# Re-planned down projection: new order of seven- and eight-product pairs, one pair's weight sums formed in place, and re-timed forming of sums and activation forms

A Trainium2 kernel in Tile, reviewed for correctness before it was run.

## The reference

~~~python
import jax, jax.numpy as jnp
from jax import lax
import numpy as np
D_MODEL = 2048
BATCH = 1
SEQ = 256
DEPTH = 1
HEAD_DIM = 128
N_FOX = 6
N_SB = 6
N_MEM = 4
N_MEM_TOK = 256
D_FF = 5632
CONV_W = 3
BLOCK_Q = 128
N_BRANCH = 3
EPS = 1e-6
FOX_W = N_FOX * HEAD_DIM
SB_W = N_SB * HEAD_DIM
MEM_W = N_MEM * HEAD_DIM
IN_COLS = 3 * FOX_W + N_FOX + 3 * SB_W + MEM_W + N_BRANCH * D_MODEL
kernel_name = 'fox_stickbreak_memory_gated_hybrid'
def rms_norm(t, g):
    tf = t.astype(jnp.float32)
    y = tf * lax.rsqrt(jnp.mean(tf * tf, axis=-1, keepdims=True) + EPS)
    return (y * g.astype(jnp.float32)).astype(t.dtype)
def split_heads(t, n):
    b, s, _ = t.shape
    return t.reshape(b, s, n, HEAD_DIM).transpose(0, 2, 1, 3)
def merge_heads(t):
    b, h, s, d = t.shape
    return t.transpose(0, 2, 1, 3).reshape(b, s, h * d)
def to_blocks(t):
    b, h, s = t.shape[:3]
    nb = s // BLOCK_Q
    t = t.reshape((b, h, nb, BLOCK_Q) + t.shape[3:])
    return jnp.moveaxis(t, 2, 0)
def from_blocks(t):
    nb, b, h, q, d = t.shape
    return jnp.moveaxis(t, 0, 2).reshape(b, h, nb * q, d)
def forgetting_attention(q, k, v, log_f):
    s_len = q.shape[2]
    scale = HEAD_DIM ** -0.5
    c = jnp.cumsum(log_f, axis=-1)
    key_pos = jnp.arange(s_len)
    def block(args):
        q_blk, c_blk, i = args
        q_pos = i * BLOCK_Q + jnp.arange(BLOCK_Q)
        s = jnp.einsum('bhqd,bhkd->bhqk', q_blk, k).astype(jnp.float32) * scale
        s = s + c_blk[..., :, None] - c[..., None, :]
        s = jnp.where(key_pos[None, :] <= q_pos[:, None], s, -jnp.inf)
        p = jax.nn.softmax(s, axis=-1)
        return jnp.einsum('bhqk,bhkd->bhqd', p.astype(v.dtype), v)
    nb = s_len // BLOCK_Q
    out = lax.map(block, (to_blocks(q), to_blocks(c), jnp.arange(nb)))
    return from_blocks(out)
def stick_breaking_attention(q, k, v):
    s_len = q.shape[2]
    scale = HEAD_DIM ** -0.5
    key_pos = jnp.arange(s_len)
    def block(args):
        q_blk, i = args
        q_pos = i * BLOCK_Q + jnp.arange(BLOCK_Q)
        z = jnp.einsum('bhqd,bhkd->bhqk', q_blk, k).astype(jnp.float32) * scale
        before = key_pos[None, :] < q_pos[:, None]
        log_beta = jax.nn.log_sigmoid(z)
        log_1m = jnp.where(before, log_beta - z, 0.0)
        log_remain = lax.cumsum(log_1m, axis=log_1m.ndim - 1, reverse=True) - log_1m
        a = jnp.where(before, jnp.exp(log_beta + log_remain), 0.0)
        return jnp.einsum('bhqk,bhkd->bhqd', a.astype(v.dtype), v)
    nb = s_len // BLOCK_Q
    out = lax.map(block, (to_blocks(q), jnp.arange(nb)))
    return from_blocks(out)
def memory_attention(q, k, v):
    s = jnp.einsum('bhqd,bhmd->bhqm', q, k).astype(jnp.float32) * (HEAD_DIM ** -0.5)
    p = jax.nn.softmax(s, axis=-1)
    return jnp.einsum('bhqm,bhmd->bhqd', p.astype(v.dtype), v)
def causal_depthwise_conv(u, w, b):
    c = u.shape[-1]
    y = lax.conv_general_dilated(u, w[:, None, :], window_strides=(1,),
                                 padding=[(CONV_W - 1, 0)],
                                 dimension_numbers=('NWC', 'WIO', 'NWC'),
                                 feature_group_count=c)
    return y + b
def setup_inputs(seed: int = 0) -> dict:
    key = jax.random.key(seed)
    ks = jax.random.split(key, 24)
    f32 = jnp.float32
    nrm = lambda k, shape, fan_in: jax.random.normal(k, shape, f32) * (fan_in ** -0.5)
    gain = lambda k, shape: 1.0 + 0.05 * jax.random.normal(k, shape, f32)
    x = jax.random.normal(ks[0], (BATCH, SEQ, D_MODEL), f32)
    mem = jax.random.normal(ks[1], (BATCH, N_MEM_TOK, D_MODEL), f32)
    b_forget = (jnp.linspace(1.0, 6.0, N_FOX, dtype=f32)[None, :]
                + 0.1 * jax.random.normal(ks[4], (DEPTH, N_FOX), f32))
    return {
        'x': x,
        'mem': mem,
        'g_mix': gain(ks[2], (DEPTH, D_MODEL)),
        'w_in': nrm(ks[3], (DEPTH, D_MODEL, IN_COLS), D_MODEL),
        'b_forget': b_forget,
        'g_q_fox': gain(ks[5], (DEPTH, HEAD_DIM)),
        'g_k_fox': gain(ks[6], (DEPTH, HEAD_DIM)),
        'g_mem': gain(ks[7], (DEPTH, D_MODEL)),
        'w_mem_kv': nrm(ks[8], (DEPTH, D_MODEL, 2 * MEM_W), D_MODEL),
        'g_q_mem': gain(ks[9], (DEPTH, HEAD_DIM)),
        'g_k_mem': gain(ks[10], (DEPTH, HEAD_DIM)),
        'w_br_fox': nrm(ks[11], (DEPTH, FOX_W, D_MODEL), FOX_W),
        'w_br_sb': nrm(ks[12], (DEPTH, SB_W, D_MODEL), SB_W),
        'w_br_mem': nrm(ks[13], (DEPTH, MEM_W, D_MODEL), MEM_W),
        'b_gate': 0.01 * jax.random.normal(ks[14], (DEPTH, N_BRANCH, D_MODEL), f32),
        'w_out': nrm(ks[15], (DEPTH, D_MODEL, D_MODEL), D_MODEL),
        'g_ffn': gain(ks[16], (DEPTH, D_MODEL)),
        'w_up': nrm(ks[17], (DEPTH, D_MODEL, 2 * D_FF), D_MODEL),
        'conv_w': nrm(ks[18], (DEPTH, CONV_W, 2 * D_FF), CONV_W),
        'conv_b': 0.01 * jax.random.normal(ks[19], (DEPTH, 2 * D_FF), f32),
        'w_down': nrm(ks[20], (DEPTH, D_FF, D_MODEL), D_FF),
    }
def reference(x, mem, g_mix, w_in, b_forget, g_q_fox, g_k_fox, g_mem, w_mem_kv,
              g_q_mem, g_k_mem, w_br_fox, w_br_sb, w_br_mem, b_gate, w_out,
              g_ffn, w_up, conv_w, conv_b, w_down):
    b, s, _ = x.shape
    cuts = np.cumsum([FOX_W, FOX_W, FOX_W, N_FOX, SB_W, SB_W, SB_W, MEM_W]).tolist()
    for l in range(DEPTH):
        h = rms_norm(x, g_mix[l])
        proj = h @ w_in[l]
        fq, fk, fv, f_logit, sq, sk, sv, mq, gates = jnp.split(proj, cuts, axis=-1)
        qa = rms_norm(split_heads(fq, N_FOX), g_q_fox[l])
        ka = rms_norm(split_heads(fk, N_FOX), g_k_fox[l])
        va = split_heads(fv, N_FOX)
        log_f = jax.nn.log_sigmoid(f_logit.astype(jnp.float32) + b_forget[l].astype(jnp.float32))
        o_fox = merge_heads(forgetting_attention(qa, ka, va, log_f.transpose(0, 2, 1)))
        o_sb = merge_heads(stick_breaking_attention(split_heads(sq, N_SB), split_heads(sk, N_SB),
                                                    split_heads(sv, N_SB)))
        mkv = rms_norm(mem, g_mem[l]) @ w_mem_kv[l]
        mk, mv = jnp.split(mkv, 2, axis=-1)
        qm = rms_norm(split_heads(mq, N_MEM), g_q_mem[l])
        km = rms_norm(split_heads(mk, N_MEM), g_k_mem[l])
        o_mem = merge_heads(memory_attention(qm, km, split_heads(mv, N_MEM)))
        g = jax.nn.sigmoid(gates.reshape(b, s, N_BRANCH, D_MODEL) + b_gate[l])
        merged = (g[:, :, 0] * (o_fox @ w_br_fox[l])
                  + g[:, :, 1] * (o_sb @ w_br_sb[l])
                  + g[:, :, 2] * (o_mem @ w_br_mem[l]))
        x = x + merged @ w_out[l]
        h2 = rms_norm(x, g_ffn[l])
        u = causal_depthwise_conv(h2 @ w_up[l], conv_w[l], conv_b[l])
        u_gate, u_val = jnp.split(u, 2, axis=-1)
        x = x + (jax.nn.silu(u_gate) * u_val) @ w_down[l]
    return x
_drawn_inputs = setup_inputs
def setup_inputs(seed=0):
    import zlib
    import numpy as np
    out = dict(_drawn_inputs(seed))
    spreads = {}
    factors = {'g_q_fox': 6.513,
     'g_k_fox': 7.273,
     'g_mem': 8.0,
     'g_q_mem': 8.0,
     'g_k_mem': 8.0,
     'b_gate': 8.0,
     'conv_b': 29.339,
     'g_ffn': 5.923}
    for name, (base, spread) in spreads.items():
        noise = np.random.default_rng([zlib.crc32(name.encode()), seed]).standard_normal(out[name].shape)
        drawn = base * np.exp(spread * noise) if base else spread * noise
        out[name] = __import__('jax').numpy.asarray(drawn.astype(out[name].dtype))
    for name, factor in factors.items():
        out[name] = (out[name] * factor).astype(out[name].dtype)
    return out
~~~

## The kernel before

This version passed the check below.

Parts that the change does not touch are left out, as marked.

~~~python
from collections import deque
from contextlib import ExitStack
import concourse.bass as bass
import concourse.tile as tile
from concourse import mybir
from concourse.masks import make_identity
from concourse._compat import with_exitstack
F32 = mybir.dt.float32
F32R = mybir.dt.float32r
AF = mybir.ActivationFunctionType
ALU = mybir.AluOpType
AX = mybir.AxisListType
P = 128
S = 256
NT = S // P
D = 2048
KT = D // P
HD = 128
N_FOX, N_SB, N_MEM = 6, 6, 4
FOX_W, SB_W, MEM_W = N_FOX * HD, N_SB * HD, N_MEM * HD
D_FF = 5632
FT = D_FF // P
EPS = 1e-6
SCALE = HD ** -0.5
NEG = -3.0e38
C_LOGIT = 3 * FOX_W
C_SB = C_LOGIT + N_FOX
C_MQ = C_SB + 3 * SB_W
C_GATE = C_MQ + MEM_W
PIECE = 1024
WBUFS = 4
SBUFS = 4
BLOCKS = 14
WINDOW = 2
PLANS = ("eeeee" + "se" + "sse" + "ssse" + "sse" + "ss" + "eee", "e" + "ssse" * 4 + "sssee")
FORM_AHEAD = (13.0, 6.0, 3.0)
ALL_FOUR = {(0, p) for p in (2, 4, 5, 7, 9)} | {(1, p) for p in range(15) if p % 3}
AHEAD = 2
GATE_PLANS = (("e" * 8, "essessee", "essessee"), ("eeesssee", "essessee", "essessee"))
GATE_SEVENS = 4
EARLY = (
    (0, 1, 1), (0, 1, 3), (0, 2, 1), (0, 2, 3), (1, 0, 1), (1, 0, 2), (1, 1, 1), (1, 1, 3), (1, 2, 1), (1, 2, 3),
    (0, 3, 1), (0, 3, 2), (1, 3, 0), (1, 3, 1), (1, 3, 2),
)
EARLY_AT = (4, 9, 14, 20, 26, 32, 38, 50, 56, 62, 68, 74, 80, 92, 94)
OUT_PLANS = ("eeesssee", "eessseee")
OUT_SEVENS = 3
NSEVEN = tuple(plan.count("s") for plan in PLANS)
@with_exitstack
# ... lines 50 to 74 left out
):
    nc = tc.nc
    nc.scalar.preload_act_table_set("natural_log_exp_and_others")
    cst = ctx.enter_context(tc.tile_pool(name="cst", bufs=1))
    wp = ctx.enter_context(tc.tile_pool(name="wp", bufs=WBUFS))
    xt_pool = ctx.enter_context(tc.tile_pool(name="xt_pool", bufs=1))
    sm = ctx.enter_context(tc.tile_pool(name="sm", bufs=4))
    idle = cst.tile([P, 384], mybir.dt.bfloat16, name="idle")
    nc.vector.memset(idle, 0.0)
    sm_pad = sm.tile([P, 160], F32, tag="pad", bufs=1, name="sm_pad")
    nc.gpsimd.memset(sm_pad, 0.0)
    ppx = ctx.enter_context(ExitStack())
    pp = ppx.enter_context(tc.tile_pool(name="pp", bufs=8, space=bass.MemoryType.PSUM))
    xrs = ctx.enter_context(ExitStack())
    xrp = xrs.enter_context(tc.tile_pool(name="xrp", bufs=1, side="right", reuse_waits="tile"))
    dram = ctx.enter_context(tc.tile_pool(name="dram", bufs=1, space=bass.MemoryType.DRAM))
    pp2 = []
    def bank(name):
        if pp2:
            return two_banks(name)[:, 0]
        return pp.tile([P, 512], F32, tag="bank", name=name)
# ... lines 96 to 102 left out
    def later(gen):
        waiting.append(gen)
    def tick():
        if not pinned[0]:
            more_sums()
        while waiting and len(active) < window[0]:
            active.append([waiting.popleft(), 0])
        for a in list(active):
            if a[1] > 0:
                a[1] -= 1
                continue
            try:
                a[1] = next(a[0]) or 0
            except StopIteration:
                active.remove(a)
    issued = set()
    extras, early, since = [], list(EARLY), [0]
    def more_sums():
        since[0] += 1
        if since[0] in EARLY_AT:
            extras.append([early_sum(*early.pop(0)), 0])
        for a in list(extras):
            if a[1] > 0:
                a[1] -= 1
                continue
            try:
                a[1] = next(a[0]) or 0
            except StopIteration:
                extras.remove(a)
    def until(*names):
        while not issued.issuperset(names):
            yield
    def finish():
        while waiting or active:
            tick()
    pinned, in_order = [True], [False]
# ... lines 139 to 141 left out
    def piece(src, a, n, name):
        raw = wp.tile([P, PIECE], F32, tag="raw", name=f"raw_{name}")
        hi = wp.tile([P, PIECE], F32R, tag="hi", bufs=SBUFS, name=f"hi_{name}")
        lo = wp.tile([P, PIECE], F32R, tag="lo", bufs=SBUFS, name=f"lo_{name}")
        m = a * n
        load = nc.sync.dma_start(raw[:, :m].rearrange("p (a n) -> p a n", a=a), src)
        if pinned[0] or in_order[0]:
            tc.keep_in_program_order(load)
        pin(nc.scalar.copy(hi[:, :m], raw[:, :m]))
# ... lines 151 to 155 left out
    def passes(o, xk, t, wh, wl, first, last):
# ... lines 157 to 160 left out
        nc.tensor.matmul(o, lhsT=xh, rhs=wl, start=False, stop=last)
    def product(x_of, w, nk, n0, n, name):
        ps = [bank(f"{name}_{t}") for t in range(NT)]
        wv = w.rearrange("(k p) n -> p k n", p=P)
        for k in range(0, nk, 2):
            a = min(2, nk - k)
            wh, wl = piece(wv[:, k : k + a, n0 : n0 + n], a, n, f"{name}_{k}")
            order = [(j, t) for j in range(a) for t in range(NT)]
            if k + a == nk:
# ... lines 170 to 177 left out
    def transposed(dst, src, g, k, name, between=None):
# ... lines 179 to 194 left out
        if between:
            low(0)
            between()
            high(1)
        else:
            high(1)
            low(0)
        low(1)
    ident = cst.tile([P, P], F32, name="ident")
    make_identity(nc, ident)
    xres = xrp.tile([P, NT, D], F32, name="xres")
    xv = x[0].rearrange("(t p) d -> p t d", p=P)
    mv = mem[0].rearrange("(t p) d -> p t d", p=P)
    memres = xt_pool.tile([P, NT, D], F32, tag="xt", name="memres")
    def load_rows(q, srcs, name):
        n = sum(r for _, r in srcs)
        rows = cst.tile([n, P], F32, name=f"rows_{name}")
# ... lines 212 to 226 left out
    bfor = cst.tile([P, N_FOX], F32, name="bfor")
    ones = cst.tile([P, P], F32, name="ones")
    nc.gpsimd.memset(ones, 1.0)
    upto = cst.tile([P, P], F32, name="upto")
# ... lines 231 to 233 left out
    after = cst.tile([P, P], F32, name="after")
# ... lines 235 to 237 left out
    qscale = cst.tile([P, 1], F32, name="qscale")
    nc.vector.memset(qscale, SCALE)
    keep_busy(7)
    gmem_c = cst.tile([P, KT], F32, name="gmem_c")
    to_columns(rows_mem, gmem_c, "mem")
    gmix_c = cst.tile([P, 2 * KT + 4], F32, name="gmix_c")
# ... lines 244 to 246 left out
    gh = cst.tile([P, 4], F32, name="gh")
    taps = cst.tile([P, 4, 2 * FT], F32, name="taps")
# ... lines 249 to 267 left out
    def rsqrt_mean(dst, ss, n, count, name):
        a = sm.tile([P, 16], F32, tag="nwa", name=f"nwa_{name}")
        t = sm.tile([P, 16], F32, tag="nwt", name=f"nwt_{name}")
        y = sm.tile([P, 16], F32, tag="nwy", name=f"nwy_{name}")
        a, t, y = a[:, :n], t[:, :n], y[:, :n]
        nc.vector.tensor_scalar(a, ss, 1.0 / count, EPS, ALU.mult, ALU.add)
        nc.scalar.activation(t, a, AF.Ln)
        nc.scalar.activation(y, t, AF.Exp, scale=-0.5)
# ... lines 276 to 278 left out
    def square_part(ss, src, n, name):
        for t in range(NT):
            junk = sm.tile([P, 512], F32, tag="junk", bufs=2, name=f"junk_{name}_{t}_{n}")
            tc.keep_in_program_order(
                nc.scalar.activation(
                    junk, src[:, t, n * 512 : (n + 1) * 512], AF.Square, accum_out=ss[:, t, n : n + 1]
                )
            )
    def row_rstd(dst, ss, name):
        tot = sm.tile([P, NT], F32, tag="tot", name=f"tot_{name}")
        nc.vector.tensor_reduce(tot, ss, AX.X, ALU.add)
        rsqrt_mean(dst, tot, NT, D, name)
    rstd = cst.tile([P, NT], F32, name="rstd")
    rstd_m = cst.tile([P, NT], F32, name="rstd_m")
    rstd_f = cst.tile([P, NT], F32, name="rstd_f")
    ssm = cst.tile([P, NT, 4], F32, name="ssm")
    ssx = cst.tile([P, NT, 4], F32, name="ssx")
    ssf = cst.tile([P, NT, 4], F32, name="ssf")
    mix = ctx.enter_context(ExitStack())
    op = mix.enter_context(tc.tile_pool(name="op", bufs=1))
    bp = mix.enter_context(tc.tile_pool(name="bp", bufs=BLOCKS))
    gp = mix.enter_context(tc.tile_pool(name="gp", bufs=4))
    def block(name, dt=F32):
        return bp.tile([P, 1024], dt, tag="blk", name=name)
# ... lines 303 to 305 left out
    def early_sum(nn, b, p):
        name = f"{nn}_{b}_{p}"
        w, c0 = (wv_in, C_GATE + b * D + nn * PIECE) if b < 3 else (wv_out, nn * PIECE)
        r = [block(f"r{j}_{name}") for j in range(2)]
        for j in range(2):
# ... lines 311 to 321 left out
        sums_of[nn, b, p] = [dram.tile([P, PIECE], F32, name=f"T{j}_{name}") for j in range(2)]
# ... lines 323 to 336 left out
    def norm_heads(ps, rs, name):
        y = plain_heads(ps, rs, name)
        ss = sm.tile([P, NT * 4], F32, tag="hss", name=f"hss_{name}")
        for t in range(NT):
            sq = sm.tile([P, 512], F32, tag="junk", bufs=2, name=f"sq_{name}_{t}")
            nc.scalar.activation(sq, y[:, t], AF.Square)
            nc.vector.tensor_reduce(
                ss[:, t * 4 : (t + 1) * 4], sq.rearrange("p (h d) -> p h d", h=4), AX.X, ALU.add
            )
        r = sm.tile([P, NT * 4], F32, tag="hr", name=f"hr_{name}")
        rsqrt_mean(r, ss, NT * 4, HD, name)
        for t in range(NT):
            yt = y[:, t].rearrange("p (h d) -> p h d", h=4)
# ... lines 350 to 353 left out
    def heads_T(y, dst, gs, delay, name):
        yield delay
        for pr in range(2):
# ... lines 357 to 364 left out
            if gs[pr] is None:
                nc.vector.tensor_copy(out_v, ps)
            else:
                nc.vector.tensor_scalar(out_v, ps, gs[pr], None, ALU.mult)
            if pr == 0:
                yield
        issued.add(name)
    memT = op.tile([P, KT, 2 * S], F32R, tag="ot", name="memT")
# ... lines 373 to 398 left out
    for k in range(KT):
# ... lines 400 to 410 left out
        elif 6 <= k < 14:
            x_piece(2 * (k - 6))
        kv_part(k, 0, *kvp.pop((k, 0)))
        if k == 3:
            later(constants())
# ... lines 416 to 419 left out
        if k == 9:
            row_rstd(rstd_m, ssm, "m")
            xT = xt_pool.tile([P, KT, 2 * S], F32R, tag="xt", name="xT")
        if k >= 9:
            transposed(xT, xres, gmix, 2 * (k - 9), "xT")
        kv_part(k, 1, *kvp.pop((k, 1)))
        tick()
    pinned[0] = False
# ... lines 428 to 437 left out
    oT = op.tile([P, N_FOX + N_SB + N_MEM, 2 * S], F32R, tag="ot", name="oT")
    def softmax_rows(dst, src, name):
        nm = sm.tile([P, 1], F32, tag="nm", name=f"nm_{name}")
        nc.vector.tensor_reduce(nm, src, AX.X, ALU.max, negate=True)
        rs = sm.tile([P, 1], F32, tag="rs", name=f"rs_{name}")
# ... lines 443 to 456 left out
    gxp = gx.enter_context(tc.tile_pool(name="gx", bufs=1, side="right", reuse_waits="tile"))
    rbc = cst.tile([P, S], F32, name="rbc")
    nrstd = cst.tile([P, NT], F32, name="nrstd")
    FS3, FS1, FS2, FS4 = range(4)
    xf = [gxp.tile([P, 4, 2, P], F32R, name=f"xf{p}") for p in range(GATE_SEVENS)]
    def x_forms(p):
        flat = xT[:, 2 * p : 2 * p + 3].rearrange("p k s -> p (k s)").bitcast(F32)
        v = flat[:, :1024].rearrange("p (k l t q) -> p k l t q", k=2, l=2, t=NT)
        d = sm.tile([P, 512], F32, tag="junk", bufs=2, name=f"xd_{p}").rearrange("p (f l q) -> p f l q", f=2, l=2)
# ... lines 466 to 524 left out
    fl = cst.tile([P, NT, N_FOX], F32, name="fl")
# ... lines 526 to 530 left out
    lf = cst.tile([P, NT, N_FOX], F32, name="lf")
    ab = cst.tile([P, NT, N_FOX], F32, name="ab")
    cq = cst.tile([P, NT, N_FOX], F32, name="cq")
# ... lines 534 to 546 left out
    def fox_head(h):
# ... lines 548 to 556 left out
        A = bank(f"fa_{h}")
        B = bank(f"fb_{h}")
# ... lines 559 to 597 left out
    def sb_head(h):
# ... lines 599 to 602 left out
        Z = bank(f"z_{h}")
# ... lines 604 to 651 left out
    def load_1k(src, name):
        at = ring[0][turns[0] % len(ring[0])]
        turns[0] += 1
        if at == "w":
            raw = wp.tile([P, PIECE], F32, tag="raw", name=name)
        else:
            raw = block(name)
        keep(nc.sync.dma_start(raw[:, : src.shape[1]], src))
        return raw
    def halves(src, name):
        n = src.shape[1]
        hi = wp.tile([P, PIECE], F32R, tag="hi", bufs=SBUFS, name=f"hi_{name}")
        lo = wp.tile([P, PIECE], F32R, tag="lo", bufs=SBUFS, name=f"lo_{name}")
# ... lines 665 to 675 left out
    def by_eight(p, src, X, name, first, last, A):
# ... lines 677 to 681 left out
        def use(k):
            def run():
                if first and k == 2 * p:
                    X.extend(bank(f"{name}_x{i}") for i in range(4))
                for t in range(NT):
                    for n in range(2):
                        triple(X[2 * t + n], A(k, t), w[k][n], first and k == 2 * p)
            return run
        def close():
# ... lines 691 to 694 left out
        k0, k1 = 2 * p, 2 * p + 1
        return [(make(k0), (lambda: None) if last else use(k0)), (make(k1), close if last else use(k1))]
    def by_seven(p, src, X, Y, name, first, last, A, F, sums=None):
        k0, k1 = 2 * p, 2 * p + 1
        w, raw = {}, {}
        add = lambda o, i: keep(nc.vector.tensor_tensor(o, o, i, ALU.add))
        def p0():
            raw[0] = load_1k(src(k0)[:, :512] if sums else src(k0), f"raw_{name}_{k0}")
            (w["00"],) = halves(raw[0][:, :512], f"{name}_{k0}")
        def p1():
            raw[1] = load_1k(src(k1), f"raw_{name}_{k1}")
            w["10"], w["11"] = halves(raw[1], f"{name}_{k1}")
# ... lines 707 to 713 left out
            add(raw[1][:, :512], raw[1][:, 512:])
        def p2():
            w["T1"], w["T3"] = halves(raw[0], f"{name}_{p}t13")
        def p3():
            w["T4"], w["T2"] = halves(raw[1], f"{name}_{p}t42")
        def u0():
            if first:
                Y.extend(bank(f"{name}_y{i}") for i in range(4))
            triple(Y[0], A(k0, 0), w["00"], first, last)
        def u1():
            triple(X[0], A(k1, 0), w["10"])
            triple(X[1], F(p, FS4), w["11"])
        def u2():
            triple(Y[2], F(p, FS1), w["T1"], first, last)
            triple(Y[3], F(p, FS3), w["T3"], first, last)
        def u3():
            triple(Y[1], F(p, FS2), w["T2"], first, last)
            triple(X[2], A(k1, 1), w["T4"])
        return [(p0, u0), (p1, u1), (p2, u2), (p3, u3)]
    gates = {}
    todo_at, g_steps = {}, []
    def behind(n, do):
        todo_at.setdefault(n, []).append(do)
    def gate_block(nn, b, plan, alone):
        name = f"g{nn}_{b}"
        src = lambda k: wv_in[:, k, C_GATE + b * D + nn * PIECE : C_GATE + b * D + (nn + 1) * PIECE]
        X, Y, bgs, gs = [], [], [], []
        s, ns = 0, plan.count("s")
# ... lines 742 to 746 left out
        def bias():
            for n in range(2):
                n0 = nn * PIECE + n * 512
                bg = gp.tile([P, 512], F32, tag="bg", name=f"bg_{name}_{n}")
                keep(nc.sync.dma_start(bg, b_gate[0, b, n0 : n0 + 512].partition_broadcast(P)))
                bgs.append(bg)
        def gather():
            gs.extend(rows_of(block(f"{name}_{n}")) for n in range(2))
            e, f = (sm.tile([P, 512], F32, tag="junk", bufs=2, name=f"{c}_{name}") for c in "ef")
            pin(nc.scalar.copy(e, Y[0]))
# ... lines 757 to 766 left out
        def evict():
            if not ns:
                gs.extend(rows_of(block(f"{name}_{n}")) for n in range(2))
            for t in range(NT):
                for n in range(2):
                    stt(gs[n][:, t], X[2 * t + n], rs(t), gs[n][:, t] if ns else bgs[n], ALU.add)
            gates[nn, b] = gs
        def curve(n):
            g = gates[nn, b][n]
            pin(nc.scalar.activation(g, g, AF.Sigmoid))
        for i, c in enumerate(plan):
            if c == "s":
                g_steps.extend(by_seven(s, src, X, Y, name, s == 0, s == ns - 1, x_of, xf_of, sums_of.get((nn, b, s))))
                s += 1
                if s == ns:
                    behind(len(g_steps) - 1, lambda: later(gather()))
            else:
                g_steps.extend(by_eight(straight.pop(0), src, X, name, i == 0, i == len(plan) - 1, x_of))
            if i == 0:
                behind(len(g_steps) - 1, bias)
        assert not straight
        end = len(g_steps) - 1
        behind(end, finish)
        behind(end if alone else end + 1, evict)
        for n in range(2):
            behind(end if alone else end + (5 if ns else 13) + n, lambda n=n: curve(n))
    def run_gates():
        for prep, _ in g_steps[:AHEAD]:
            prep()
        for i, (_, use) in enumerate(g_steps):
            if i + AHEAD < len(g_steps):
                g_steps[i + AHEAD][0]()
            use()
            for f in todo_at.pop(i, []):
                f()
            tick()
        assert not todo_at
        g_steps.clear()
    def first_pin():
# ... lines 806 to 808 left out
    def merged_fixed(acc, n):
        yield 2
        tps = []
        for pr in range(2):
            mT[2 * n + pr] = block(f"mT_{n}_{pr}", F32R).rearrange("p (j s) -> p j s", j=2)
            tps.append(bank(f"mt_{n}_{pr}"))
            for j in range(2):
                for t in range(NT):
# ... lines 817 to 846 left out
    for nn in range(2):
        for b in range(3):
            gate_block(nn, b, GATE_PLANS[nn][b], b == 2)
            if nn == 0 and b == 0:
                behind(len(g_steps) - 1, first_pin)
                behind(len(g_steps) - 1, more_raws)
        run_gates()
        pinned[0] = False
        if nn == 1:
            gx.close()
            xrs2 = ctx.enter_context(ExitStack())
            xrp2 = xrs2.enter_context(tc.tile_pool(name="xrp2", bufs=1, side="right", reuse_waits="tile"))
            xres = xrp2.tile([P, NT, D], F32, name="xagain")
            again = [slice(n * 512, (n + 1) * 512) for n in range(4)]
        for n in range(2 * nn, 2 * nn + 2):
            n0 = n * 512
            gate = [gates[nn, b][n % 2] for b in range(3)]
            acc = rows_of(block(f"acc_{n}"))
            for i, (w, k0, nk, b) in enumerate(branches):
                if nn == 1 and again:
                    c = again.pop(0)
                    nc.gpsimd.dma_start(xres[:, :, c], xv[:, :, c])
                for p in {(2, 1): (0,), (2, 2): (1,), (3, 0): (2,)}.get((n, i), ()):
                    m_forms(p)
                ps = product(lambda k: oT[:, k0 + k], w[0], nk, n0, 512, f"b{n}_{b}")
                for t in range(NT):
                    g = gate[b]
                    if i == 0:
                        nc.vector.tensor_tensor(acc[:, t], g[:, t], ps[t], ALU.mult)
                    else:
                        nc.vector.tensor_tensor(g[:, t], g[:, t], ps[t], ALU.mult)
                        nc.vector.tensor_tensor(acc[:, t], acc[:, t], g[:, t], ALU.add)
            later(merged_T(acc, n) if n % 2 == 0 else merged_fixed(acc, n))
    hT = xt_pool.tile([P, KT, 2 * S], F32R, tag="xt", name="hT")
    rb = sm.tile([P, 512], F32, tag="junk", bufs=2, name="rb")[:, :S].rearrange("p (t s) -> p t s", t=NT)
# ... lines 882 to 897 left out
    xkeep = [dram.tile([P, NT, 512], F32, name=f"xkeep{n}") for n in range(4)]
# ... lines 899 to 903 left out
    def out_block(nn, plan):
        name = f"o{nn}"
        src = lambda k: wv_out[:, k, nn * PIECE : (nn + 1) * PIECE]
        X, Y = [], []
        s, ns = 0, plan.count("s")
        straight = list(range(ns, KT // 2))
        xr = lambda t, n: xres[:, t, nn * PIECE + n * 512 : nn * PIECE + (n + 1) * 512]
        tt = lambda o, a, b, op=ALU.add: keep(nc.vector.tensor_tensor(o, a, b, op))
        e, f = [], []
        def part(j):
            if j == 0:
                e.append(sm.tile([P, 512], F32, tag="junk", bufs=2, name=f"e_{name}"))
                f.append(sm.tile([P, 512], F32, tag="junk", bufs=2, name=f"f_{name}"))
# ... lines 917 to 919 left out
            elif j == 1:
                tt(f[0], e[0], Y[2])
                tt(e[0], e[0], Y[3])
                tt(xr(0, 1), xr(0, 1), f[0], ALU.subtract)
            else:
                tt(xr(1, 0), xr(1, 0), e[0])
                tt(e[0], e[0], Y[2])
# ... lines 927 to 934 left out
        for i, c in enumerate(plan):
            if c == "s":
                g_steps.extend(by_seven(s, src, X, Y, name, s == 0, s == ns - 1, m_of, mf_of, sums_of.get((nn, 3, s))))
                s += 1
                if s == ns:
                    for j in range(3):
                        behind(len(g_steps) - 1 + j, lambda j=j: part(j))
            else:
                g_steps.extend(by_eight(straight.pop(0), src, X, name, i == 0, i == len(plan) - 1, m_of))
        assert not straight
        behind(len(g_steps) - 1 if nn else len(g_steps), results)
    ring[0], turns[0] = "wbwbwbw", 0
    assert not early and not extras
    for nn in range(2):
        out_block(nn, OUT_PLANS[nn])
# ... lines 950 to 955 left out
    pp2.append(pp2x.enter_context(tc.tile_pool(name="pp2", bufs=4, space=bass.MemoryType.PSUM, reuse_waits="tile")))
    def two_banks(name):
        return pp2[0].tile([P, 2, 512], F32, tag="pair", name=name)
    ff = ctx.enter_context(tc.tile_pool(name="ff", bufs=1, reuse_waits="tile"))
    aT = ff.tile([P, FT, 2 * S], F32R, name="aT")
# ... lines 961 to 965 left out
    def conv_pool():
        assert not waiting and not active
        xrs2.close()
        sp = side.enter_context(tc.tile_pool(name="sp", bufs=2, reuse_waits="tile"))
        cp = uv.enter_context(tc.tile_pool(name="cp", bufs=4, side="right", reuse_waits="tile"))
        us = [cp.tile([P, 2, S + 2], F32, bufs=1, name=f"u{i}") for i in range(2)]
        for u in us:
            nc.vector.memset(u[:, :, 0:2], 0.0)
        cps.extend((cp, us, sp))
    def scratch(name):
        return sm.tile([P, 512], F32, tag="junk", bufs=2, name=name).rearrange("p (i s) -> p i s", i=2)
    def conv(ps, f, s):
        cp, us, _ = cps
        u = us[f // 2 % 2]
        taps_of = lambda j, i: taps[:, j, s * FT + f + i : s * FT + f + i + 1]
        tail = f >= FT - 4 and s == 1
        cr = scratch(f"cr_{f}_{s}")
        nc.scalar.copy(cr, ps[:, :, S:])
# ... lines 984 to 987 left out
        y = cp.tile([P, 2, S], F32, tag="y", name=f"y_{f}_{s}")
# ... lines 989 to 997 left out
        if s == 0:
            nc.scalar.activation(y, y, AF.Silu)
            ys[f] = y
        else:
            g = ys.pop(f)
            nc.vector.tensor_tensor(g, g, y, ALU.mult)
            if tail:
                yield
            a = aT[:, f : f + 2]
            nc.scalar.copy(a[:, :, :S], g)
            if tail:
                yield
            nc.vector.tensor_tensor(a[:, :, S:], g, a[:, :, :S].bitcast(F32), ALU.subtract)
            ended.append(f)
    ended = []
    made = {}
    asked = [(0, p) for p in range(NSEVEN[0])] + [(1, p) for p in range(NSEVEN[1])]
    def weight_sums(nb, p):
        n0 = nb * PIECE
        r = [
            cps[2].tile([P, 2, 512], F32, tag=f"r{j}", bufs=1 + j, name=f"r{j}_{nb}_{p}") for j in range(2)
        ]
        for j, n in ((1, 1), (1, 0), (0, 1), (0, 0)):
            tc.keep_in_program_order(
                nc.sync.dma_start(r[j][:, n], dv[:, 2 * p + j, n0 + n * 512 : n0 + (n + 1) * 512])
            )
            yield 1
        yield 1
        add = lambda o, i: tc.keep_in_program_order(nc.vector.tensor_tensor(o, o, i, ALU.add))
        four = (nb, p) in ALL_FOUR
        add(r[0][:, 0], r[0][:, 1])
        if four:
# ... lines 1030 to 1033 left out
        made[nb, p] = [dram.tile([P, PIECE], F32, name=f"T{j}_{nb}_{p}") for j in range(1 + four)]
# ... lines 1035 to 1039 left out
    kept = {}
    to_form = list(range(max(NSEVEN)))
    def early_forms(p):
        keep = tc.keep_in_program_order
        flat = aT[:, 2 * p : 2 * p + 3].rearrange("p k s -> p (k s)").bitcast(F32)
        v = flat[:, :1024].rearrange("p (k l t q) -> p k l t q", k=2, l=2, t=NT)
        whole = cps[2].tile([P, 512], F32, tag="fr", bufs=1, name=f"fr_{p}")
        r = whole.rearrange("p (f q) -> p f q", f=4)
        d = whole.rearrange("p (l f q) -> p f l q", l=2, f=2)
        two = flat[:, : 2 * 640].rearrange("p (a b) -> p a b", b=640)[:, :, :512]
        two = two.rearrange("p a (l t q) -> p a l t q", l=2, t=NT)[:, :, :, 0]
        tt = nc.vector.tensor_tensor
        keep(tt(d, two, v[:, 0, :, 1].unsqueeze(1).to_broadcast([P, 2, 2, P]), ALU.subtract))
        keep(tt(r[:, :2], r[:, :2], r[:, 2:], ALU.add))
        yield 1
        keep(tt(r[:, 2:], v[:, :, 0, 0], v[:, :, 1, 0], ALU.add))
        keep(nc.vector.scalar_tensor_tensor(r[:, FS2], r[:, FS1], -1.0, r[:, FS2], ALU.mult, ALU.subtract))
        keep(tt(r[:, FS4], r[:, FS2], r[:, FS4], ALU.add))
        kept[p] = dram.tile([P, 512], F32, name=f"F_{p}")
        yield 1
        nc.gpsimd.dma_start(kept[p], whole)
    adding, n_ticks = [], [0]
    def add_on():
        for a in list(adding):
            if a[1] > 1:
                a[1] -= 1
                continue
            try:
                a[1] = next(a[0])
            except StopIteration:
                adding.remove(a)
    for f0 in range(0, FT, 4):
        for s in range(2):
            pairs = [two_banks(f"u{f0 + i}_{s}") for i in (0, 2)]
            c0 = s * D_FF + f0 * P
            for k in range(0, KT, 2):
                hi, lo = piece(upv[:, k : k + 2, c0 : c0 + 512], 2, 512, f"u{f0}_{s}_{k}")
                for j in range(2):
                    first, last = k + j == 0, k + j == KT - 1
                    for i, part in ((0, hi), (1, hi), (0, lo), (1, lo), (2, hi), (3, hi), (2, lo), (3, lo)):
                        ps = pairs[i // 2][:, i % 2]
                        c = slice(i * P, (i + 1) * P)
                        if part is hi:
                            nc.tensor.matmul(ps, lhsT=hi[:, j, c], rhs=hT[:, k + j, :], start=first, stop=False)
                        else:
                            nc.tensor.matmul(ps[:, :S], lhsT=lo[:, j, c], rhs=hT[:, k + j, :S], start=False, stop=last)
                n_ticks[0] += 1
                if asked and n_ticks[0] > 8 and n_ticks[0] % 6 == 2:
                    adding.append([weight_sums(*asked.pop(0)), 0])
                if to_form and n_ticks[0] % 8 == 5 and 2 * to_form[0] in ended:
                    adding.append([early_forms(to_form.pop(0)), 0])
                add_on()
                tick()
            if not cps:
                conv_pool()
            for i in (0, 2):
                later(conv(pairs[i // 2], f0 + i, s))
    assert not asked and not to_form
    while adding:
        add_on()
    dn = []
    def down_pool():
        if not dn:
            assert len(cps) == 3 and len(ended) == FT // 2
            uv.close()
            side.close()
            dn.append(ctx.enter_context(tc.tile_pool(name="dn", bufs=4, side="right", reuse_waits="tile")))
# ... lines 1107 to 1109 left out
    sf = xt_pool.tile([P, KT * 512], F32R, tag="xt", name="sf")
# ... lines 1111 to 1121 left out
    def form_slot(p):
        if p % 2 not in slots:
            slots[1] = down_pool().tile([P, 512], F32, tag="fr", bufs=1, name="fr")
        return slots[p % 2]
    def forms(p):
        to, last = form_of(p, slice(0, 3)), form_of(p, FS4)
        row = lambda: form_slot(p).rearrange("p (f q) -> p f q", f=4)
# ... lines 1129 to 1140 left out
    def buffer(name):
        turn[0] += 1
        if turn[0] > 10 and turn[0] % 3 == 0:
            return down_pool().tile([P, PIECE], F32, tag="more", bufs=2, name=name)
        return wp.tile([P, PIECE], F32, tag="raw", name=name)
# ... lines 1146 to 1149 left out
    def parts(src, name):
        n = src.shape[1]
        hi = wp.tile([P, PIECE], F32R, tag="hi", bufs=SBUFS, name=f"hi_{name}")
        lo = wp.tile([P, PIECE], F32R, tag="lo", bufs=SBUFS, name=f"lo_{name}")
# ... lines 1154 to 1163 left out
    def f_of(p, f):
        to = form_of(p, f)
        return to[:, 0], to[:, 1]
    steps = []
    def eight(p, n0, X, first, last):
        w = {}
        def make(k):
            def prep():
                w[k] = parts(load(dv[:, k, n0 : n0 + PIECE], f"d{n0}_{k}"), f"d{n0}_{k}")
            return prep
        def use(k):
            def run():
                for t in range(NT):
                    for n in range(2):
                        three(X()[t][n], *a_of(k, t), w[k][n], first and k == 2 * p)
            return run
        def close():
# ... lines 1181 to 1184 left out
        k0, k1 = 2 * p, 2 * p + 1
        steps.append((make(k0), (lambda: None) if last else use(k0)))
        steps.append((make(k1), close if last else use(k1)))
    def seven(p, n0, X, Y, first, last):
        k0, k1 = 2 * p, 2 * p + 1
        name = f"{n0}_{p}"
        w, raw = {}, {}
        four = (n0 // PIECE, p) in ALL_FOUR
        def p0():
            n = 512 if four else PIECE
            raw[0] = load(dv[:, k0, n0 : n0 + n], f"s{n0}_{k0}")
            (w["00"],) = parts(raw[0][:, :512], f"s{n0}_{k0}")
        def p1():
            raw[1] = load(dv[:, k1, n0 : n0 + PIECE], f"s{n0}_{k1}")
            w["10"], w["11"] = parts(raw[1], f"s{n0}_{k1}")
        def p2():
            raw[2] = load(made[n0 // PIECE, p][0], f"t{name}")
            raw[3] = down_pool().tile([P, PIECE], F32, tag="t13", bufs=2, name=f"t13_{name}")
            if four:
                keep(nc.sync.dma_start(raw[3], made[n0 // PIECE, p][1]))
            else:
                keep(nc.vector.tensor_tensor(raw[3][:, :512], raw[0][:, :512], raw[0][:, 512:], ALU.add))
                keep(nc.vector.tensor_tensor(raw[3][:, 512:], raw[0][:, 512:], raw[1][:, 512:], ALU.add))
            w["T4"], w["T2"] = parts(raw[2], f"t42_{name}")
        def p3():
            w["T1"], w["T3"] = parts(raw[3], f"t13_{name}")
        def u0():
            three(Y()[0], *a_of(k0, 0), w["00"], first, last)
        def u1():
            three(X()[0][0], *a_of(k1, 0), w["10"])
            three(X()[0][1], *f_of(p, FS4), w["11"])
        def u2():
            three(Y()[1], *f_of(p, FS2), w["T2"], first, last)
            three(X()[1][0], *a_of(k1, 1), w["T4"])
        def u3():
            three(Y()[2], *f_of(p, FS1), w["T1"], first, last)
            three(Y()[3], *f_of(p, FS3), w["T3"], first, last)
        steps.extend(((p0, u0), (p1, u1), (p2, u2), (p3, u3)))
    xrows = {}
    def residual(nb):
        for t in range(NT):
            for n in range(2):
                xrows[nb, t, n] = down_pool().tile([P, 512], F32, tag="xr", name=f"xr_{nb}_{t}_{n}")
                nc.gpsimd.dma_start(xrows[nb, t, n], xkeep[2 * nb + n][:, t])
    def gather(nb, Y):
        yield 2
        xr = lambda t, n: xrows[nb, t, n]
        e, f = (sm.tile([P, 512], F32, tag="junk", bufs=2, name=f"{c}_{nb}") for c in "ef")
        tt = nc.vector.tensor_tensor
        keep(nc.scalar.copy(e, Y[0]))
# ... lines 1235 to 1245 left out
    def start(nb):
# ... lines 1247 to 1249 left out
        else:
            pp2x.close()
            pp3 = ctx.enter_context(tc.tile_pool(name="pp3", bufs=8, space=bass.MemoryType.PSUM, reuse_waits="tile"))
            b = [pp3.tile([P, 512], F32, tag="bank", name=f"d{nb}_{i}") for i in range(8)]
# ... lines 1254 to 1256 left out
    def results(nb):
        for t in range(NT):
            for n in range(2):
                parts_ = 2 if (nb, t, n) == (1, 1, 1) else 1
                for i in range(parts_):
                    w = 512 // parts_
                    oc = slice(i * w, (i + 1) * w)
                    xc = slice(nb * PIECE + n * 512 + i * w, nb * PIECE + n * 512 + (i + 1) * w)
                    xr = xrows[nb, t, n][:, oc]
                    keep(nc.vector.tensor_tensor(xr, xr, banks[nb][0][t][n][:, oc], ALU.add))
                    (nc.scalar if nb else nc.gpsimd).dma_start(ov[:, t, xc], xr)
    after_step, begin, times = {}, {}, []
    def at(n, do):
        after_step.setdefault(n, []).append(do)
    for nb, plan in enumerate(PLANS):
        n0 = nb * PIECE
        ns, s = plan.count("s"), 0
        X, Y = (lambda nb=nb: banks[nb][0]), (lambda nb=nb: banks[nb][1])
        straight = list(range(FT // 2 - 1, ns - 1, -1)) if nb else list(range(ns, FT // 2))
        n_done = 0
        if nb == 0:
            at(-1, lambda: start(0))
        for i, c in enumerate(plan):
            if c == "s":
                begin.setdefault(s, sum(times))
                seven(s, n0, X, Y, s == 0, s == ns - 1)
                s += 1
                if s == ns:
                    at(len(steps) - 1, lambda nb=nb: later(gather(nb, banks[nb][1])))
            else:
                eight(straight.pop(0), n0, X, i == 0, i == len(plan) - 1)
                n_done += 1
                if n_done == 4:
                    at(len(steps) - 1, lambda nb=nb: residual(nb))
            times.extend([1.19] * 4 if c == "s" else [2.72] * 2)
        assert s == ns and not straight
        at(len(steps) - 1, finish)
        at(len(steps) - 1, lambda nb=nb: results(nb))
        if nb == 0:
            at(len(steps) - 1, lambda: start(1))
    for p in sorted(begin):
        for do, ahead in zip(forms(p), FORM_AHEAD):
            sum_t, n = 0.0, 0
            while sum_t + times[n] <= begin[p] - ahead:
                sum_t += times[n]
                n += 1
            at(max(n - 1, 6 if p == 1 else 0), do)
    window[0] = 4
    for f in after_step.pop(-1):
        f()
    for prep, _ in steps[:AHEAD]:
        prep()
    for i, (_, use) in enumerate(steps):
        if i + AHEAD < len(steps):
            steps[i + AHEAD][0]()
        use()
        todo = after_step.pop(i, [])
        for f in todo:
            f()
        tick()
    finish()
_INS = [
# ... lines 1319 to 1321 left out
_OUTS = [((1, 256, 2048), 'float32')]
def kernel(**inputs):
# ... lines 1324 to 1330 left out
    for name in _INS:
        a = _np.ascontiguousarray(inputs[name])
        arrays[f"in_{name}_dram"] = a
        args.append(nc.dram_tensor(f"in_{name}_dram", a.shape, _mybir.dt.from_np(a.dtype), kind="ExternalInput").ap())
    for i, (shape, dtype) in enumerate(_OUTS):
        dt = _mybir.dt.from_np(_np.dtype(dtype))
        args.append(nc.dram_tensor(f"out_{i}_dram", shape, dt, kind="ExternalOutput").ap())
# ... lines 1338 to 1343 left out
~~~

## The change

The change evens out work between the up and down projections. Pair (0, 9) no longer has its weight sums written to DRAM in advance: it loads its two weight rows and forms T1 to T4 in place. The remaining 24 sums are started at every seventh tick, and the activation forms are timed so that their adds are issued in the ticks between the adds of the sums. Block 0's plan, the set of pairs with all four sums stored, and the lead times of form 13 are retuned to match.

~~~diff
--- before.py
+++ after.py
@@ -31,11 +31,13 @@
 WBUFS = 4
 SBUFS = 4
 BLOCKS = 14
 WINDOW = 2
-PLANS = ("eeeee" + "se" + "sse" + "ssse" + "sse" + "ss" + "eee", "e" + "ssse" * 4 + "sssee")
+PLANS = ("eeeee" + "sse" * 2 + "ssse" + "sse" + "s" + "eee", "e" + "ssse" * 4 + "sssee")
+FORM_AT = (4, 5, 6)
 FORM_AHEAD = (13.0, 6.0, 3.0)
-ALL_FOUR = {(0, p) for p in (2, 4, 5, 7, 9)} | {(1, p) for p in range(15) if p % 3}
+ALL_FOUR = {(0, p) for p in (1, 3, 5, 6, 8)} | {(1, p) for p in range(15) if p % 3 or p == 12}
+HERE = {(0, 9)}
 AHEAD = 2
 GATE_PLANS = (("e" * 8, "essessee", "essessee"), ("eeesssee", "essessee", "essessee"))
 GATE_SEVENS = 4
 EARLY = (
@@ -1011,8 +1013,9 @@
             ended.append(f)
     ended = []
     made = {}
     asked = [(0, p) for p in range(NSEVEN[0])] + [(1, p) for p in range(NSEVEN[1])]
+    asked = [a for a in asked if a not in HERE]
     def weight_sums(nb, p):
         n0 = nb * PIECE
         r = [
             cps[2].tile([P, 2, 512], F32, tag=f"r{j}", bufs=1 + j, name=f"r{j}_{nb}_{p}") for j in range(2)
@@ -1057,9 +1060,9 @@
         keep(tt(r[:, FS4], r[:, FS2], r[:, FS4], ALU.add))
         kept[p] = dram.tile([P, 512], F32, name=f"F_{p}")
         yield 1
         nc.gpsimd.dma_start(kept[p], whole)
-    adding, n_ticks = [], [0]
+    adding, n_ticks, n_form = [], [0], [0]
     def add_on():
         for a in list(adding):
             if a[1] > 1:
                 a[1] -= 1
@@ -1083,12 +1086,14 @@
                             nc.tensor.matmul(ps, lhsT=hi[:, j, c], rhs=hT[:, k + j, :], start=first, stop=False)
                         else:
                             nc.tensor.matmul(ps[:, :S], lhsT=lo[:, j, c], rhs=hT[:, k + j, :S], start=False, stop=last)
                 n_ticks[0] += 1
-                if asked and n_ticks[0] > 8 and n_ticks[0] % 6 == 2:
+                if asked and n_ticks[0] > 8 and n_ticks[0] % 7 == 2:
                     adding.append([weight_sums(*asked.pop(0)), 0])
-                if to_form and n_ticks[0] % 8 == 5 and 2 * to_form[0] in ended:
-                    adding.append([early_forms(to_form.pop(0)), 0])
+                if to_form and n_ticks[0] >= n_form[0] and n_ticks[0] % 8 in FORM_AT and 1 < n_ticks[0] % 7 < 6:
+                    if 2 * to_form[0] in ended:
+                        adding.append([early_forms(to_form.pop(0)), 0])
+                        n_form[0] = n_ticks[0] + 6
                 add_on()
                 tick()
             if not cps:
                 conv_pool()
@@ -1196,8 +1201,19 @@
             (w["00"],) = parts(raw[0][:, :512], f"s{n0}_{k0}")
         def p1():
             raw[1] = load(dv[:, k1, n0 : n0 + PIECE], f"s{n0}_{k1}")
             w["10"], w["11"] = parts(raw[1], f"s{n0}_{k1}")
+        def q1():
+            p1()
+            for c in (0, 512):
+                o, i = raw[0][:, c : c + 512], raw[c // 512][:, 512:]
+                keep(nc.vector.tensor_tensor(o, o, i, ALU.add))
+        def q2():
+            w["T1"], w["T3"] = parts(raw[0], f"t13_{name}")
+            for o, i in ((raw[1][:, 512:], raw[0][:, :512]), (raw[1][:, :512], raw[1][:, 512:])):
+                keep(nc.vector.tensor_tensor(o, o, i, ALU.add))
+        def q3():
+            w["T4"], w["T2"] = parts(raw[1], f"t42_{name}")
         def p2():
             raw[2] = load(made[n0 // PIECE, p][0], f"t{name}")
             raw[3] = down_pool().tile([P, PIECE], F32, tag="t13", bufs=2, name=f"t13_{name}")
             if four:
@@ -1218,9 +1234,12 @@
             three(X()[1][0], *a_of(k1, 1), w["T4"])
         def u3():
             three(Y()[2], *f_of(p, FS1), w["T1"], first, last)
             three(Y()[3], *f_of(p, FS3), w["T3"], first, last)
-        steps.extend(((p0, u0), (p1, u1), (p2, u2), (p3, u3)))
+        if (n0 // PIECE, p) in HERE:
+            steps.extend(((p0, u0), (q1, u1), (q2, u3), (q3, u2)))
+        else:
+            steps.extend(((p0, u0), (p1, u1), (p2, u2), (p3, u3)))
     xrows = {}
     def residual(nb):
         for t in range(NT):
             for n in range(2):
@@ -1294,9 +1313,9 @@
         at(len(steps) - 1, lambda nb=nb: results(nb))
         if nb == 0:
             at(len(steps) - 1, lambda: start(1))
     for p in sorted(begin):
-        for do, ahead in zip(forms(p), FORM_AHEAD):
+        for do, ahead in zip(forms(p), (22.0, 13.0, 10.5) if p == 13 else FORM_AHEAD):
             sum_t, n = 0.0, 0
             while sum_t + times[n] <= begin[p] - ahead:
                 sum_t += times[n]
                 n += 1
~~~

## The check

The check is the build for the chip, then a run in the instruction-level simulator with its race detector on. The run must end, and the outputs must be finite and agree with the reference within bounds. The ways it can end:

A. it passes
B. a data race: two accesses to the same memory (SBUF, PSUM or DRAM) that nothing orders, a PSUM bank conflict among them
C. a semaphore race: a wait that different increments can meet, or an increment or clear that is not ordered with a wait and can change what the wait sees
D. deadlock or hang: instructions wait on each other for ever, whether the build finds the cycle, the simulator stops, or the run times out
E. NaN or inf turns up in an output or on the way
F. wrong values: finite, but they differ from the reference by more than the check allows
G. a read of memory that was never written or still holds another tile's data, or an access out of bounds
H. the build refuses the kernel: no space, an operand or instruction that the hardware rules do not allow, or a check of the builder such as low-precision accumulation
I. the chip stops the program with an error

## The review, before the run

**Plan and counts.** The new `PLANS[0]` has 10 `s` and 12 `e`, so it still covers 22 pairs and `NSEVEN` stays (10, 15). `asked` has 24 entries. The condition `n_ticks[0] % 7 == 2` above 8 holds at 9, 16, …, 170, which is exactly 24 of the 176 ticks. `conv_pool()` runs after tick 8, so `cps[2]` exists at tick 9.

**Early forms.** The new condition, with the spacing of 6, allows about one issue per group of eight ticks and none at 76–78 or 132–134. Walking it gives 30, 37, 44, 52, 60, 68, 86, 93, 100, 108, 116, 124, 142, 149 and 156. Each comes well after its conv block, so `assert not asked and not to_form` holds. `fr` has one buffer, but the three-part generators do not overlap.

**In-place path for (0, 9).**
- It is not in `ALL_FOUR`, so `p0` loads all 1024 columns.
- `q1` gives B00+B01 and then B01+B11, the same T1 and T3 as the non-four branch of `p2`. The `00`, `10` and `11` splits come earlier in program order.
- `q2` gives T2 = B11+T1 and then T4 = B10+T2, and `q3` splits them as T4, T2.
- The uses are swapped to `u3`, `u2` to match. `made[0, 9]` is never read.
- The raw slots are released by earlier preps, so no cycle appears.

**Stored sums.** `weight_sums` and `seven` both test the same `ALL_FOUR`, so adding (1, 12) is consistent.

**Opening `down_pool`.** `begin[1]` falls from 37.4 to 31.96, so form 1's first part moves from step 7 to the floor of 6. Six ticks have then run. The assertion `len(ended) == FT // 2` needs both tail convs to be done. The two visible tail yields fit, but part of `conv` is not shown, so some doubt remains.

**Staging slots of the forms: the least trusted place.** `return slots[p % 2]` gives two fixed tiles, reused without a fresh allocation. Forms 11 and 13 therefore share `slots[1]`. Tile orders accesses by program order, so form 13's load must be emitted after form 11's last read. The three parts appear to be load, high half and low half, and the low half must read the original row from the slot.

Block 0 lasts 112.88 in the `times` model. `begin[11]` = 187.00 and `begin[13]` = 201.96. Step boundaries there are 177.48, 178.67, 179.86, 181.05, 182.24, 183.43 and 184.62.

| part | target | boundary | step |
|---|---|---|---|
| 11, first | 174.00 | 172.04 | 105 |
| 11, second | 181.00 | 179.86 | 109 |
| 13, first (lead 22) | 179.96 | 179.86 | 109 |
| 11, third | 184.00 | 183.43 | 112 |
| 13, second | 188.96 | 188.19 | 116 |

At step 109 form 11's second part runs first, and then form 13 is loaded over the same tile. At step 112 form 11's third part reads the slot, which now holds form 13. Its low half becomes x13 − hi11, so pair 11 multiplies with roughly form 13's activations in output columns 1024–2047.

Every access is ordered and initialised, so neither the race detector nor the stale-tile check has cause to object. The old lead of 13 put this load at 188.19, after 183.43. A lead of at most about 18.5 would be needed.

The other sharing pairs hold. The tight ones, 4/6 and 12/14, tie on one step (boundaries 51.68 and 191.76), and `sorted(begin)` puts the older form's last part first.

The error replaces two of 44 contraction tiles in half of the output, far above rounding. It would be harmless only if the unseen third part does not read `row()`. That is unlikely, since `row` is a lambda shared between the parts and a low half needs the unrounded value.

**PSUM.** In the swapped order each Y bank still gets its own first and last flags. `gather` is queued after the last use.

Chances: A 0.20, B 0.02, C 0.01, D 0.04, E 0.01, F 0.62, G 0.02, H 0.07, I 0.01

Forecast: F

## The result

The version gave wrong values.

~~~text
output 0 (1, 256, 2048): relative error 2.493e-01 (under 2e-2 is asked for); farthest at (0, 235, 1164): 57.71443176269531 for -14.498401641845703
~~~

## The repair

A later version passed the same check. Against the failing version:

~~~diff
--- before.py
+++ after.py
@@ -29,19 +29,19 @@
 C_GATE = C_MQ + MEM_W
 PIECE = 1024
 WBUFS = 4
 SBUFS = 4
 BLOCKS = 14
 WINDOW = 2
 PLANS = ("eeeee" + "sse" * 2 + "ssse" + "sse" + "s" + "eee", "e" + "ssse" * 4 + "sssee")
 FORM_AT = (4, 5, 6)
 FORM_AHEAD = (13.0, 6.0, 3.0)
-ALL_FOUR = {(0, p) for p in (1, 3, 5, 6, 8)} | {(1, p) for p in range(15) if p % 3 or p == 12}
+ALL_FOUR = {(0, p) for p in (1, 3, 5, 6, 8)} | {(1, p) for p in range(15) if p % 3 and p != 13}
 HERE = {(0, 9)}
 AHEAD = 2
 GATE_PLANS = (("e" * 8, "essessee", "essessee"), ("eeesssee", "essessee", "essessee"))
 GATE_SEVENS = 4
 EARLY = (
     (0, 1, 1), (0, 1, 3), (0, 2, 1), (0, 2, 3), (1, 0, 1), (1, 0, 2), (1, 1, 1), (1, 1, 3), (1, 2, 1), (1, 2, 3),
     (0, 3, 1), (0, 3, 2), (1, 3, 0), (1, 3, 1), (1, 3, 2),
 )
 EARLY_AT = (4, 9, 14, 20, 26, 32, 38, 50, 56, 62, 68, 74, 80, 92, 94)
@@ -1202,21 +1202,21 @@
         def p1():
             raw[1] = load(dv[:, k1, n0 : n0 + PIECE], f"s{n0}_{k1}")
             w["10"], w["11"] = parts(raw[1], f"s{n0}_{k1}")
         def q1():
             p1()
             for c in (0, 512):
                 o, i = raw[0][:, c : c + 512], raw[c // 512][:, 512:]
                 keep(nc.vector.tensor_tensor(o, o, i, ALU.add))
         def q2():
-            w["T1"], w["T3"] = parts(raw[0], f"t13_{name}")
             for o, i in ((raw[1][:, 512:], raw[0][:, :512]), (raw[1][:, :512], raw[1][:, 512:])):
                 keep(nc.vector.tensor_tensor(o, o, i, ALU.add))
+            w["T1"], w["T3"] = parts(raw[0], f"t13_{name}")
         def q3():
             w["T4"], w["T2"] = parts(raw[1], f"t42_{name}")
         def p2():
             raw[2] = load(made[n0 // PIECE, p][0], f"t{name}")
             raw[3] = down_pool().tile([P, PIECE], F32, tag="t13", bufs=2, name=f"t13_{name}")
             if four:
                 keep(nc.sync.dma_start(raw[3], made[n0 // PIECE, p][1]))
             else:
                 keep(nc.vector.tensor_tensor(raw[3][:, :512], raw[0][:, :512], raw[0][:, 512:], ALU.add))
@@ -1307,25 +1307,30 @@
                 n_done += 1
                 if n_done == 4:
                     at(len(steps) - 1, lambda nb=nb: residual(nb))
             times.extend([1.19] * 4 if c == "s" else [2.72] * 2)
         assert s == ns and not straight
         at(len(steps) - 1, finish)
         at(len(steps) - 1, lambda nb=nb: results(nb))
         if nb == 0:
             at(len(steps) - 1, lambda: start(1))
+    free = {0: 0, 1: 6}
     for p in sorted(begin):
-        for do, ahead in zip(forms(p), (22.0, 13.0, 10.5) if p == 13 else FORM_AHEAD):
+        steps_of = []
+        for ahead in (22.0, 13.0, 10.5) if p == 13 else FORM_AHEAD:
             sum_t, n = 0.0, 0
             while sum_t + times[n] <= begin[p] - ahead:
                 sum_t += times[n]
                 n += 1
-            at(max(n - 1, 6 if p == 1 else 0), do)
+            steps_of.append(max([n - 1, free[p % 2]] + steps_of))
+        free[p % 2] = steps_of[-1]
+        for n, do in zip(steps_of, forms(p)):
+            at(n, do)
     window[0] = 4
     for f in after_step.pop(-1):
         f()
     for prep, _ in steps[:AHEAD]:
         prep()
     for i, (_, use) in enumerate(steps):
         if i + AHEAD < len(steps):
             steps[i + AHEAD][0]()
         use()
~~~

## Which parts matter

Each of these was run through the same check:

- only the part of the repair at lines 38 to 38 (from `ALL_FOUR = {(0, p) for p in (1, 3, 5, 6, 8)} | {(1, p) for p in range(`) of the failing version: gave wrong values, as before
- only the part of the repair at lines 1211 to 1214 (from `w["T1"], w["T3"] = parts(raw[0], f"t13_{name}")`) of the failing version: gave wrong values, as before
- the repair without its part at lines 38 to 38 (from `ALL_FOUR = {(0, p) for p in (1, 3, 5, 6, 8)} | {(1, p) for p in range(`) of the failing version: passed the check
- the repair without its part at lines 1211 to 1214 (from `w["T1"], w["T3"] = parts(raw[0], f"t13_{name}")`) of the failing version: passed the check

## Why

**The fault.** The change gave form 13 its own lead times in `zip(forms(p), (22.0, 13.0, 10.5) if p == 13 else FORM_AHEAD)`. The raw forms are staged in tiles that `return slots[p % 2]` picks by parity, so forms 11 and 13 share one tile. Nothing in the failing loop compared the first part of a form with the last part of the form before it in the same slot.

In the `times` model block 0 takes 12 × 5.44 + 10 × 4.76 = 112.88, and `begin[11]` is 187.00 and `begin[13]` 201.96. Each of these parts runs after the last step that ends by `begin[p] - ahead`.

- Form 11, second part: target 181.00, last boundary 179.86, step 109.
- Form 13, first part: target 179.96, boundary 179.86, also step 109, and after form 11's part because `sorted(begin)` registers 11 first.
- Form 11, third part: target 184.00, boundary 183.43, step 112.

So form 13's first part is issued three steps before form 11's third part. If the first part fills the slot and the third reads it, form 11 is finished from form 13's data. Pair 11 then multiplies with wrong activations in some or all of the four products that call `f_of`.

With the old lead of 13.0, form 13 came in at step 116, after step 112.

Pairs 10 to 14 are sevens only in block 1, so the damage falls in columns 1024 to 2047. The reported farthest point, column 1164, lies there. Every access is initialised and follows the issue order, which fits a finite wrong result and no race report.

**The repair.** The loop now keeps `free[p % 2]`, the step of the last part in each slot, and takes `max([n - 1, free[p % 2]] + steps_of)`. For form 13 the first part becomes max(109, 112) = 112. It runs there after form 11's third part, because form 11 is registered first. Working through the other forms, none changes step; forms 4/6 and 12/14 already tie on one step in the right order. The scheduling edit therefore moves exactly one action. It restores the order of use of the slot, so it is a cure.

**The other two parts.**
- `ALL_FOUR` decides whether a pair's T1 and T3 sums are read back from DRAM or formed from the loaded weight rows, which gives the same sums.
- The swap in `q2` only moves the split of `raw[0]` past two adds that write `raw[1]`; neither add writes `raw[0]`.

Each of these alone still gave wrong values, and the repair passed with each one left out in turn. Both passing partial repairs contain the scheduling edit, and all failing versions lack it.

**Not settled.** The scheduling edit alone, and the other two parts together without it, are not run. The bodies of the three parts of `forms` are left out, so which halves or forms are spoiled is inferred. The size 2.493e-01 was not derived. A lead a little below 18.53 for form 13's first part (201.96 − 183.43) should also do; not run.

## On a chip

The same harm should occur on a chip: the wrong order is in the instructions as issued, so correct synchronisation faithfully carries it out and the output is finite and wrong. This rests on the kernel's code and the step arithmetic; no chip run is shown.

## The review in hindsight

The review was right in letter and, as far as the runs show, in cause. The deciding step was to read `return slots[p % 2]` as two fixed tiles with no fresh allocation. It then put the parts of forms 11 and 13 on one list of step boundaries: "At step 109 form 11's second part runs first, and then form 13 is loaded over the same tile."

It also checked the other sharing pairs and found that 4/6 and 12/14 tie safely. The repair confirms this, since its `free` bookkeeping moves none of them. Its bound of about 18.5 for the lead agrees with 18.53.

One estimate is loose. "The error replaces two of 44 contraction tiles in half of the output" treats all of pair 11 as spoiled. In `seven`, three of the seven products (in `u0`, `u1` and the second of `u2`) take `a_of` and are untouched; only the four with `f_of` use the forms. The forecast did not depend on that figure.

## What to carry to other kernels

When a change moves a load earlier into a staging tile that is picked by an index and never allocated afresh, list the load next to every remaining read of the previous contents on one time line. Here a lead tuned for a single item crossed its slot neighbour, although the uniform leads kept the order. Automatic ordering follows the program as written, so a refill issued too early can give finite wrong values and no race report. Where a schedule is computed from leads, enforce the slot's order in the schedule itself, as `free[p % 2]` does, and check which action runs first where two fall on one step.
